# Router logits computed expert-major, biased per partition, and turned back through PSUM for top-k; some PE zeroing matmuls and waits moved

A Trainium2 kernel in raw Bass, reviewed for correctness before it was run.

## The reference

~~~python
import jax, jax.numpy as jnp
from jax import lax
import numpy as np
D_MODEL = 1024
BATCH = 1
SEQ = 256
DEPTH = 1
CHUNK = 64
WINDOW = 128
WINDOW_CHUNKS = WINDOW // CHUNK
HEAD_DIM = 64
N_Q_HEADS = D_MODEL // HEAD_DIM
N_KV_HEADS = 2
GQA_GROUP = N_Q_HEADS // N_KV_HEADS
ATTN_DIM = N_Q_HEADS * HEAD_DIM
KV_DIM = N_KV_HEADS * HEAD_DIM
POOL_WINDOWS = (2, 4, 8, 16)
N_POOL_GROUPS = len(POOL_WINDOWS)
POOL_DIM = D_MODEL // 2
POOL_GROUP_DIM = POOL_DIM // N_POOL_GROUPS
SPLITS = [ATTN_DIM, ATTN_DIM + KV_DIM, ATTN_DIM + 2 * KV_DIM,
          ATTN_DIM + 2 * KV_DIM + POOL_DIM, ATTN_DIM + 2 * KV_DIM + POOL_DIM + D_MODEL]
IN_DIM = ATTN_DIM + 2 * KV_DIM + POOL_DIM + 2 * D_MODEL
N_EXPERTS = 32
TOP_K = 4
D_FF = D_MODEL
SWIGLU_ALPHA = 1.702
SWIGLU_LIMIT = 7.0
MOE_BLOCK = 256
LN_EPS = 1e-5
DEEPNORM_ALPHA = (2 * DEPTH) ** 0.25
DEEPNORM_BETA = (8 * DEPTH) ** -0.25
NEG_INF = -1e30
kernel_name = "hybrid_swa_sink_pool_moe_deepnorm"
def layer_norm(x, g, b):
    xf = x.astype(jnp.float32)
    mu = jnp.mean(xf, axis=-1, keepdims=True)
    var = jnp.mean(jnp.square(xf - mu), axis=-1, keepdims=True)
    y = (xf - mu) * lax.rsqrt(var + LN_EPS) * g.astype(jnp.float32) + b.astype(jnp.float32)
    return y.astype(x.dtype)
def sliding_window_sink_attention(q, k, v, sinks):
    B, S = q.shape[0], q.shape[1]
    nc = S // CHUNK
    qc = q.reshape(B, nc, CHUNK, N_KV_HEADS, GQA_GROUP, HEAD_DIM)
    def band(t):
        t = t.reshape(B, nc, CHUNK, N_KV_HEADS, HEAD_DIM)
        t = jnp.pad(t, ((0, 0), (WINDOW_CHUNKS - 1, 0), (0, 0), (0, 0), (0, 0)))
        return jnp.concatenate([t[:, i:i + nc] for i in range(WINDOW_CHUNKS)], axis=2)
    kb, vb = band(k), band(v)
    scores = jnp.einsum('bnqhgd,bnkhd->bnhgqk', qc, kb,
                        preferred_element_type=jnp.float32) * (HEAD_DIM ** -0.5)
    key_chunk = (jnp.arange(nc)[:, None] - (WINDOW_CHUNKS - 1)
                 + jnp.arange(WINDOW_CHUNKS * CHUNK)[None, :] // CHUNK)
    valid = key_chunk >= 0
    scores = jnp.where(valid[None, :, None, None, None, :], scores, NEG_INF)
    sink = sinks.astype(jnp.float32).reshape(N_KV_HEADS, GQA_GROUP)[None, None, :, :, None, None]
    m = jnp.maximum(jnp.max(scores, axis=-1, keepdims=True), sink)
    p = jnp.exp(scores - m)
    denom = jnp.sum(p, axis=-1, keepdims=True) + jnp.exp(sink - m)
    probs = (p / denom).astype(v.dtype)
    o = jnp.einsum('bnhgqk,bnkhd->bnqhgd', probs, vb)
    return o.reshape(B, S, ATTN_DIM)
def multiscale_pool(u, w_mix, scale):
    B, S = u.shape[0], u.shape[1]
    uf = u.astype(jnp.float32).reshape(B, S, N_POOL_GROUPS, POOL_GROUP_DIM)
    pos1 = jnp.arange(1, S + 1)
    outs = []
    for g, w in enumerate(POOL_WINDOWS):
        ug = uf[:, :, g]
        csum = jnp.concatenate([jnp.zeros((B, w, POOL_GROUP_DIM), jnp.float32),
                                jnp.cumsum(ug, axis=1)], axis=1)
        window_sum = csum[:, w:] - csum[:, :S]
        count = jnp.minimum(pos1, w).astype(jnp.float32)[None, :, None]
        outs.append(window_sum / count - ug)
    r = jnp.stack(outs, axis=2).astype(u.dtype)
    y = jnp.einsum('bsgc,gcd->bsgd', r, w_mix).reshape(B, S, POOL_DIM)
    return y * scale
def hybrid_mixer(x, w_in, b_in, sinks, w_o_attn, w_pool_mix, pool_scale, w_o_pool, w_out):
    B, S, _ = x.shape
    proj = x @ w_in + b_in
    q, k, v, u, g_attn, g_pool = jnp.split(proj, SPLITS, axis=-1)
    q = q.reshape(B, S, N_Q_HEADS, HEAD_DIM)
    k = k.reshape(B, S, N_KV_HEADS, HEAD_DIM)
    v = v.reshape(B, S, N_KV_HEADS, HEAD_DIM)
    y_attn = sliding_window_sink_attention(q, k, v, sinks) @ w_o_attn
    y_pool = multiscale_pool(u, w_pool_mix, pool_scale) @ w_o_pool
    merged = jax.nn.sigmoid(g_attn) * y_attn + jax.nn.sigmoid(g_pool) * y_pool
    return merged @ w_out
def topk_moe(h, w_router, b_router, w_gu, b_gu, w_down, b_down):
    B, S, D = h.shape
    T = B * S
    n_assign = T * TOP_K
    n_blocks = -(-n_assign // MOE_BLOCK) + N_EXPERTS
    ht = h.reshape(T, D)
    logits = (ht @ w_router + b_router).astype(jnp.float32)
    top_v, top_e = lax.top_k(logits, TOP_K)
    gates = jax.nn.softmax(top_v, axis=-1)
    flat_e = top_e.reshape(-1)
    order = jnp.argsort(flat_e)
    sorted_e = flat_e[order]
    counts = jnp.bincount(flat_e, length=N_EXPERTS)
    padded = ((counts + MOE_BLOCK - 1) // MOE_BLOCK) * MOE_BLOCK
    pad_end = jnp.cumsum(padded)
    pad_start = pad_end - padded
    start = jnp.cumsum(counts) - counts
    rank = jnp.arange(n_assign) - start[sorted_e]
    dest = pad_start[sorted_e] + rank
    slot_tok = jnp.full((n_blocks * MOE_BLOCK,), T, jnp.int32).at[dest].set(
        (order // TOP_K).astype(jnp.int32))
    slot_gate = jnp.zeros((n_blocks * MOE_BLOCK,), jnp.float32).at[dest].set(
        gates.reshape(-1)[order])
    block_expert = jnp.minimum(
        jnp.searchsorted(pad_end // MOE_BLOCK, jnp.arange(n_blocks), side='right'),
        N_EXPERTS - 1).astype(jnp.int32)
    ht_pad = jnp.concatenate([ht, jnp.zeros((1, D), ht.dtype)], axis=0)
    def expert_block(args):
        e, tok = args
        xb = ht_pad[tok]
        gu = xb @ w_gu[e] + b_gu[e]
        gate = jnp.minimum(gu[:, :D_FF], SWIGLU_LIMIT)
        up = jnp.clip(gu[:, D_FF:], -SWIGLU_LIMIT, SWIGLU_LIMIT)
        act = (up + 1) * (gate * jax.nn.sigmoid(SWIGLU_ALPHA * gate))
        return act @ w_down[e] + b_down[e]
    ys = lax.map(expert_block, (block_expert, slot_tok.reshape(n_blocks, MOE_BLOCK)))
    ys = ys.reshape(-1, D).astype(jnp.float32) * slot_gate[:, None]
    out = jax.ops.segment_sum(ys, slot_tok, num_segments=T + 1)[:T]
    return out.astype(h.dtype).reshape(B, S, D)
def setup_inputs(seed: int = 0) -> dict:
    key = jax.random.key(seed)
    ks = jax.random.split(key, 20)
    L, D = DEPTH, D_MODEL
    nrm = lambda k, shape, s: jax.random.normal(k, shape, jnp.float32) * s
    return {
        "x": nrm(ks[0], (BATCH, SEQ, D), 1.0),
        "w_in": nrm(ks[1], (L, D, IN_DIM), D ** -0.5),
        "b_in": nrm(ks[2], (L, IN_DIM), 0.01),
        "sinks": nrm(ks[3], (L, N_Q_HEADS), 0.5),
        "w_o_attn": nrm(ks[4], (L, ATTN_DIM, D), ATTN_DIM ** -0.5),
        "w_pool_mix": nrm(ks[5], (L, N_POOL_GROUPS, POOL_GROUP_DIM, POOL_GROUP_DIM), POOL_GROUP_DIM ** -0.5),
        "pool_scale": 1.0 + nrm(ks[6], (L, POOL_DIM), 0.02),
        "w_o_pool": nrm(ks[7], (L, POOL_DIM, D), POOL_DIM ** -0.5),
        "w_out": nrm(ks[8], (L, D, D), DEEPNORM_BETA * D ** -0.5),
        "ln1_g": 1.0 + nrm(ks[9], (L, D), 0.02),
        "ln1_b": nrm(ks[10], (L, D), 0.02),
        "w_router": nrm(ks[11], (L, D, N_EXPERTS), D ** -0.5),
        "b_router": nrm(ks[12], (L, N_EXPERTS), 0.01),
        "w_gu": nrm(ks[13], (L, N_EXPERTS, D, 2 * D_FF), D ** -0.5),
        "b_gu": nrm(ks[14], (L, N_EXPERTS, 2 * D_FF), 0.01),
        "w_down": nrm(ks[15], (L, N_EXPERTS, D_FF, D), DEEPNORM_BETA * D_FF ** -0.5),
        "b_down": nrm(ks[16], (L, N_EXPERTS, D), 0.01),
        "ln2_g": 1.0 + nrm(ks[17], (L, D), 0.02),
        "ln2_b": nrm(ks[18], (L, D), 0.02),
    }
def reference(x, w_in, b_in, sinks, w_o_attn, w_pool_mix, pool_scale, w_o_pool, w_out,
              ln1_g, ln1_b, w_router, b_router, w_gu, b_gu, w_down, b_down, ln2_g, ln2_b):
    for l in range(DEPTH):
        h = hybrid_mixer(x, w_in[l], b_in[l], sinks[l], w_o_attn[l], w_pool_mix[l],
                         pool_scale[l], w_o_pool[l], w_out[l])
        x = layer_norm(DEEPNORM_ALPHA * x + h, ln1_g[l], ln1_b[l])
        h = topk_moe(x, w_router[l], b_router[l], w_gu[l], b_gu[l], w_down[l], b_down[l])
        x = layer_norm(DEEPNORM_ALPHA * x + h, ln2_g[l], ln2_b[l])
    return x
_drawn_inputs = setup_inputs
def setup_inputs(seed=0):
    import zlib
    import numpy as np
    out = dict(_drawn_inputs(seed))
    spreads = {}
    factors = {'b_in': 8.0,
     'sinks': 8.0,
     'pool_scale': 4.711,
     'b_router': 3.417,
     'b_gu': 8.0,
     'b_down': 8.0,
     'ln2_g': 2.872,
     'ln2_b': 2.903}
    for name, (base, spread) in spreads.items():
        noise = np.random.default_rng([zlib.crc32(name.encode()), seed]).standard_normal(out[name].shape)
        drawn = base * np.exp(spread * noise) if base else spread * noise
        out[name] = __import__('jax').numpy.asarray(drawn.astype(out[name].dtype))
    for name, factor in factors.items():
        out[name] = (out[name] * factor).astype(out[name].dtype)
    return out
~~~

## The kernel before

This version passed the check below.

Parts that the change does not touch are left out, as marked.

~~~python
from contextlib import ExitStack
import concourse.bass as bass
from concourse import mybir
F32 = mybir.dt.float32
BF16 = mybir.dt.bfloat16
I32 = mybir.dt.int32
U32 = mybir.dt.uint32
ALU = mybir.AluOpType
ACT = mybir.ActivationFunctionType
AX = mybir.AxisListType
P = 128
D = 1024
SEQ = 256
NT = SEQ // P
KD = D // P
CH = 64
HD = 64
NH = D // HD
NKV = 2
NG = 4
PAD = 16
NE = 32
TOPK = 4
F = D
CAP = 64
ROUNDS = SEQ // CAP
SLOTS = 12
GU_CHUNKS = KD
DN_CHUNKS = KD // 2
SLOT = 2 * D
ALPHA = 2 ** 0.25
EPS = 1e-5
NEG = -1e30
SW_ALPHA = 1.702
SW_LIMIT = 7.0
# ... lines 36 to 39 left out
TURNS = (["x0", "x1", "x2", "x3", "k", "v", "rows", "q0", "q1", "q2", "q3", "u0", "u1", "ga0"]
# ... lines 41 to 45 left out
assert len(TURNS) % 4 == 2
def turn(name):
    t = TURNS.index(name)
    return t % 4, t // 4
def build_layer(nc, x, w_in, b_in, sinks, w_o_attn, w_pool_mix, pool_scale, w_o_pool, w_out, ln1_g, ln1_b,
                w_router, b_router, w_gu, b_gu, w_down, b_down, ln2_g, ln2_b, out):
    ctx = ExitStack()
    with ctx:
        def sb(name, shape, dt=F32):
            return ctx.enter_context(nc.sbuf_tensor(name, shape, dt))
        def sem(name):
            return ctx.enter_context(nc.semaphore(name))
        ring = sb("ring", [P, SLOTS, SLOT])
        xs = sb("xs", [P, NT, D])
        feat = sb("feat", [P, KD, SEQ])
        qln = sb("qln", [P, 2 * D])
        small = sb("small", [P, SLOT])
        ur = sb("ur", [P, NG * (PAD + 2 * SEQ)])
        gates = sb("gates", [P, 2, KD, SEQ])
        probs = sb("probs", [P, NT, NH * P])
        work = sb("work", [P, 2 * NH * P])
        bias3 = sb("bias3", [3 * NE, 3 * D], BF16)
        sel3 = sb("sel3", [3 * NE, NE], BF16)
        one_e = sb("one_e", [3 * NE, 2, CAP], BF16)
        oT = sb("oT", [P, 2 * NG * (PAD + SEQ)])
        ident = sb("ident", [P, P])
        before = sb("before", [P, P], BF16)
        ones = sb("ones", [P, P], BF16)
        slot_no = sb("slot_no", [P, 2, CAP])
        zeros = sb("zeros", [P, 512], BF16)
        wrt = sb("wrt", [P, KD, NE])
        cols = sb("cols", [P, 33])
        sink_b = sb("sink_b", [P, NH])
        br_b = sb("br_b", [P, NE])
        inv_n = sb("inv_n", [P, PAD])
        smax = sb("smax", [P, NT, NH])
        ssum = sb("ssum", [P, NT, NH])
        sden = sb("sden", [P, NT, NH])
        stats = sb("stats", [P, NT, 2, 6])
        mv = sb("mv", [P, NT, 2])
        rstd = sb("rstd", [P, NT, 1])
        shift = sb("shift", [P, 1])
        logit = sb("logit", [P, NT, NE])
        top = sb("top", [P, NT, 8])
        topi = sb("topi", [P, NT, 8], U32)
        topf = sb("topf", [P, NT, TOPK])
        tex = sb("tex", [P, NT, TOPK])
        tsum = sb("tsum", [P, NT])
        chosen = sb("chosen", [P, NT, NE], BF16)
        gate1 = sb("gate1", [P, NT, NE])
        rank1 = sb("rank1", [P, NT, NE])
        rank_n = sb("rank_n", [P, NT, ROUNDS * NE + 2])
        gate_n = sb("gate_n", [P, NT, ROUNDS * NE])
        most = sb("most", [P, 1])
        most_i = sb("most_i", [P, 1], I32)
        qT = qln[:, :].rearrange("p (m s) -> p m s", m=KD)
        halves = (slice(0, 512), slice(512, D))
        ln_g, ln_b = qln[:, 0:D], qln[:, D:2 * D]
        uT = ur[:, 0:NG * (PAD + SEQ)].rearrange("p (g s) -> p g s", g=NG)
        rT = ur[:, NG * (PAD + SEQ):].rearrange("p (g s) -> p g s", g=NG)
        wmix = small[:, 0:512].rearrange("p (g n) -> p g n", g=NG)
        vs = small[:, 512:1024].rearrange("p (c n) -> p c n", c=4)
        kT = small[:, 1024:1536].rearrange("p (i s) -> p i s", i=NKV)
        bv = small[:, 1536:1664]
# ... lines 110 to 113 left out
        kv_w = work[:, 0:SLOT].rearrange("p (k n) -> p k n", k=KD)
        probsT = [work[:, t * NH * P:(t + 1) * NH * P].rearrange("p (h q) -> p h q", h=NH) for t in range(NT)]
        bias_raw = work[0:3 * NE, 0:3 * D]
        xg = work[:, 0:1024].rearrange("p (k i j) -> p k i j", k=KD, i=2)
        gate_c = work[:, 1024:1536]
        up_c = work[:, 1536:2048]
        sig = work[:, 2048:2560]
        actT = work[:, 2560:3072].rearrange("p (f h j) -> p f h j", f=4, h=2)
        spreadT = work[:, 3072:3584].rearrange("p (t h q) -> p t h q", t=NT, h=2)
        flat = feat[:, :, :].rearrange("p k s -> p (k s)")
        ye = [flat[:, h * 512:(h + 1) * 512] for h in range(2)]
        pick = work[:, 3840:4096].rearrange("p (t i j) -> p t i j", t=NT, i=2)
        spread = flat[:, 1024:1408].rearrange("p (t i j) -> p t i j", t=NT, i=3)
        hit, hitg = [a.rearrange("p (t s e) -> p t s e", t=NT, s=TOPK)
                     for a in (work[:, 3584:3840], flat[:, 1408:1664])]
        annex = ([probs[:, t, :] for t in range(NT)] + [small[:, :], ur[:, 0:SLOT], oT[:, 0:SLOT]]
                 + [gates[:, a, :, :].rearrange("p k s -> p (k s)") for a in range(2)])
        wide = ctx.enter_context(nc.psum_tensor("wide", [P, 4, 512], F32))
        bank = [ctx.enter_context(nc.psum_tensor(f"bank{i}", [P, 512], F32)) for i in range(4)]
        scores = wide[:, :, :].rearrange("p b (h k) -> p (b h) k", k=P)
        gate_ps, up_ps, down_ps, turn_ps = bank
        rank0_ps = bank[turn("logits0")[0]][:, NE:2 * NE]
        consts = sem("consts")
        x_in = [sem(f"x_in{c}") for c in range(4)]
        small_in = sem("small_in")
        late_in = sem("late_in")
        mix_in = {}
        bank_full = [sem(f"bank_full{i}") for i in range(4)]
        bank_free = [sem(f"bank_free{i}") for i in range(4)]
        mask_set = sem("mask_set")
        scores_ready = sem("scores_ready")
        scores_read = sem("scores_read")
        shifted = sem("shifted")
        exps_ready = sem("exps_ready")
        probs_ready = sem("probs_ready")
        pooled = sem("pooled")
        q_used = sem("q_used")
        merged = sem("merged")
        var_ready = sem("var_ready")
        std_ready = sem("std_ready")
        scale_ready = sem("scale_ready")
        pool_normed = sem("pool_normed")
        act_normed = sem("act_normed")
        scaled = sem("scaled")
        normed = sem("normed")
        ln1_in = sem("ln1_in")
        ln2_in = sem("ln2_in")
        v_moved = sem("v_moved")
        bias_in = sem("bias_in")
        pool_step = sem("pool_step")
        bias_split = sem("bias_split")
        k_moved = sem("k_moved")
        pick_first = sem("pick_first")
        rank0_done = sem("rank0_done")
        top_shift = sem("top_shift")
        top_exp = sem("top_exp")
        chosen_ready = sem("chosen_ready")
        flag_ready = sem("flag_ready")
        zeros_ready = sem("zeros_ready")
        dve_step = sem("dve_step")
        act_step = sem("act_step")
        slot_free = [sem(f"slot_free{i}") for i in range(SLOTS)]
        slot_full = [sem(f"slot_full{i}") for i in range(SLOTS)]
        annex_free = [sem(f"annex_free{i}") for i in range(len(annex))]
        annex_full = [sem(f"annex_full{i}") for i in range(len(annex))]
        pick_ready = sem("pick_ready")
        spread_ready = sem("spread_ready")
        one_ready = sem("one_ready")
        gathered = sem("gathered")
        xg_ready = sem("xg_ready")
        combined = sem("combined")
        gate_done = sem("gate_done")
        up_done = sem("up_done")
        gate_clamped = sem("gate_clamped")
# ... lines 188 to 203 left out
        MIX = ([f"q{j}" for j in range(4)] + ["u0", "u1"] + [f"ga{j}" for j in range(4)]
# ... lines 205 to 207 left out
        LAST = {name: {"op": f"yp{2 * int(name[-1]) + 1}", "oa": f"ya{name[-1]}", "wo": "h11"}.get(name[:2], name)
# ... lines 209 to 213 left out
        def _(sp):
# ... lines 215 to 220 left out
                             w_in_v[:, 4 * g:4 * g + 4, KV0:U0]).then_inc(mix_in[f"kv{g}"], 16)
            b = b_in[0]
            sp.dma_start(rows[0:9, :], b[0:KV0 + P].rearrange("(m c) -> m c", c=P)).then_inc(small_in, 16)
            sp.dma_start(rows[9:29, :], b[U0:].rearrange("(m c) -> m c", c=P)).then_inc(small_in, 16)
            sp.dma_start(rows[29:33, :], pool_scale[0].rearrange("(m c) -> m c", c=P)).then_inc(small_in, 16)
            sp.dma_start(bv[:, :], b[KV0 + P:U0].partition_broadcast(P)).then_inc(small_in, 16)
            sp.dma_start(sink_b[:, :], sinks[0].partition_broadcast(P)).then_inc(small_in, 16)
            woa = w_o_attn[0].rearrange("(k p) n -> p k n", p=P)
            wop = w_o_pool[0].rearrange("(k p) n -> p k n", p=P)
            wo = w_out[0].rearrange("(k p) n -> p k n", p=P)
            def wait_step(name):
                i, before_ = turn(name)
                sp.wait_ge(bank_full[i], before_ + 1)
            for i, name in enumerate(MIX):
                s, j = i % SLOTS, int(name[-1])
                if i >= SLOTS:
                    wait_step(LAST[MIX[s]])
                got = mix_in[name]
                if name == "u0":
                    sp.dma_start(wmix[:, :, :], w_pool_mix[0].rearrange("g c d -> c g d")).then_inc(late_in, 16)
                    sp.dma_start(wrt[:, :, :], w_router[0].rearrange("(k p) e -> p k e", p=P)).then_inc(late_in, 16)
                    sp.dma_start(br_b[:, :], b_router[0].partition_broadcast(P)).then_inc(late_in, 16)
                if name[0] == "q":
                    sp.dma_start(slot(s, k=KD), w_in_v[:, :, j * 256:(j + 1) * 256]).then_inc(got, 16)
                elif name[:2] in ("u0", "u1"):
                    sp.dma_start(slot(s, k=KD), w_in_v[:, :, U0 + j * 256:U0 + (j + 1) * 256]).then_inc(got, 16)
                elif name[:2] in ("ga", "gp"):
                    c0 = (GA0 if name[1] == "a" else GP0) + j * 256
                    sp.dma_start(slot(s, k=KD), w_in_v[:, :, c0:c0 + 256]).then_inc(got, 16)
                elif name[:2] == "op":
                    sp.dma_start(slot(s, k=NG), wop[:, :, j * 512:(j + 1) * 512]).then_inc(got, 16)
                elif name[:2] == "oa":
                    sp.dma_start(slot(s, k=KD), woa[:, :, j * 256:(j + 1) * 256]).then_inc(got, 16)
                else:
                    sp.dma_start(slot(s, k=2), wo[:, 2 * j:2 * j + 2, :]).then_inc(got, 16)
            sp.wait_ge(scores_ready, 2)
            sp.dma_start(ln_g, ln1_g[0].partition_broadcast(P)).then_inc(ln1_in, 16)
            sp.dma_start(ln_b, ln1_b[0].partition_broadcast(P)).then_inc(ln1_in, 16)
            wait_step("o11")
            for i in range(3):
                rows_ = slice(i * NE, (i + 1) * NE)
                sp.dma_start(bias_raw[rows_, 0:2 * D], b_gu[0]).then_inc(bias_in, 16)
                sp.dma_start(bias_raw[rows_, 2 * D:], b_down[0]).then_inc(bias_in, 16)
# ... lines 264 to 271 left out
            def load_first(q, e, chunks):
                for i in chunks:
                    sp.wait_ge(slot_free[i], q if i in front else 2 * q)
                    load_chunk(e, i, ring[:, i, :], slot_full[i])
            def load_second(q, e, chunks, fresh=False):
                for i in chunks:
                    if i in front:
# ... lines 279 to 334 left out
        def _(pool):
            pool.memset(ident[:, :], 0.0).then_inc(consts, 1)
            pool.memset(ones[:, :], 1.0).then_inc(consts, 1)
            pool.memset(sel3[:, :], 0.0).then_inc(consts, 1)
# ... lines 339 to 343 left out
            pool.memset(oT[:, :], 0.0).then_inc(consts, 1)
            pool.memset(zeros[:, :], 0.0).then_inc(consts, 1)
            pool.affine_select(out=before[:, :], in_=ones[:, :], compare_op=ALU.is_gt, fill=0.0, base=0,
                               pattern=[[1, P]], channel_multiplier=-1).then_inc(consts, 1)
            pool.iota(slot_no[:, :, :], pattern=[[0, 2], [1, CAP]], base=0, channel_multiplier=0,
                      allow_small_or_imprecise_dtypes=True).then_inc(consts, 1)
            pool.iota(inv_n[:, :], pattern=[[1, PAD]], base=1, channel_multiplier=0,
                      allow_small_or_imprecise_dtypes=True).then_inc(consts, 1)
            for i in range(3):
                pool.affine_select(out=sel3[:, :], in_=sel3[:, :], compare_op=ALU.not_equal, fill=1.0,
# ... lines 354 to 371 left out
            for i, cut in enumerate(halves):
                pool.wait_ge(act_normed, i + 1)
                pool.tensor_tensor(xs[:, 0, cut], xs[:, 0, cut], ln_g[:, cut], ALU.mult).then_inc(scaled, 1)
                pool.wait_ge(scaled, i + 1)
                pool.tensor_tensor(xs[:, 0, cut], xs[:, 0, cut], ln_b[:, cut], ALU.add).then_inc(pool_normed, 1)
        CONSTS = 14
        @block.scalar
        def _(act):
            def full(name):
                i, before_ = turn(name)
                act.wait_ge(bank_full[i], before_ + 1)
                return bank[i]
            def free(name):
                return bank_free[turn(name)[0]]
            def turn_x(c):
                t, g = c // 2, c % 2
                ps = full(f"x{c}")
                act.activation(feat[:, 4 * g:4 * g + 4, t * P:(t + 1) * P],
                               ps[:, :].rearrange("p (k s) -> p k s", k=4), ACT.Copy).then_inc(free(f"x{c}"), 1)
            turn_x(0)
            turn_x(2)
# ... lines 393 to 402 left out
            for j in range(4):
                ps = full(f"q{j}")
                if j == 0:
                    act.wait_ge(bank_free[turn("rows")[0]], turn("rows")[1] + 1)
                for i in range(2):
                    m = 2 * j + i
                    ins = act.activation(qT[:, m, :], ps[:, i * SEQ:(i + 1) * SEQ], ACT.Identity,
                                         bias=cols[:, m:m + 1])
                ins.then_inc(free(f"q{j}"), 1)
            for t in range(NT):
                act.wait_ge(shifted, t + 1)
                act.activation(probs[:, t, :], probs[:, t, :], ACT.Exp).then_inc(act_step, 1)
                act.activation(sden[:, t, :], sden[:, t, :], ACT.Exp).then_inc(exps_ready, 1)
            def sigmoid(a, j):
                name = f"g{'ap'[a]}{j}"
                ps = full(name)
                for i in range(2):
                    m = 2 * j + i
                    c = 13 + a * KD + m
                    ins = act.activation(gates[:, a, m, :], ps[:, i * SEQ:(i + 1) * SEQ], ACT.Sigmoid,
                                         bias=cols[:, c:c + 1])
                ins.then_inc(free(name), 1)
            def turn_probs(t):
                for c in (0, 2):
                    name = f"pt{t}{c}"
                    ps = full(name)
                    act.activation(probsT[t][:, 4 * c:4 * c + 4, :],
                                   ps[:, :].rearrange("p (h q) -> p h q", h=4), ACT.Copy).then_inc(free(name), 1)
            for j in range(4):
                sigmoid(0, j)
# ... lines 433 to 441 left out
            for t in range(NT):
                root(t)
                for g in range(2):
                    ps = full(f"t{2 * t + g}")
                    act.activation(feat[:, 4 * g:4 * g + 4, t * P:(t + 1) * P],
                                   ps[:, :].rearrange("p (k s) -> p k s", k=4),
                                   ACT.Copy).then_inc(free(f"t{2 * t + g}"), 1)
            act.wait_ge(normed, 2 * NT)
            act.dma_start(ln_g, ln2_g[0].partition_broadcast(P)).then_inc(ln2_in, 16)
            act.dma_start(ln_b, ln2_b[0].partition_broadcast(P)).then_inc(ln2_in, 16)
            act.wait_ge(top_shift, 1)
            act.activation(tex[:, :, :], tex[:, :, :], ACT.Exp).then_inc(top_exp, 1)
# ... lines 454 to 462 left out
            def take_rows(n, i):
                act.wait_ge(down_done, n + 1)
                part = slice(CAP * i, CAP * i + CAP)
                act.activation(ye[0][part, :], down_ps[part, :], ACT.Copy).then_inc(ye_ready, 1)
            def pair(q, more=True):
                take_sigmoid(2 * q)
                take_rows(2 * q, 0)
# ... lines 470 to 496 left out
        def _(pe):
# ... lines 498 to 515 left out
            for c in range(4):
                pe.wait_ge(bank_free[turn(f"x{c}")[0]], turn(f"x{c}")[1] + 1)
            for k in range(KD):
                if k % 4 == 0:
# ... lines 520 to 529 left out
            pe.wait_ge(small_in, 5 * 16)
            pe.transpose(ps[:, 0:33], rows[:, :], ident[0:33, 0:33]).then_inc(full("rows"), 1)
            def project(name, weight, rhs, ks):
                ps = take(name)
# ... lines 534 to 542 left out
            def score(t):
                if t == 0:
                    pe.wait_ge(mask_set, 1)
                    pe.wait_ge(k_moved, 2 * 16)
                    for name in ("k", "q0", "q1", "q2", "q3"):
                        pe.wait_ge(bank_free[turn(name)[0]], turn(name)[1] + 1)
                else:
                    pe.wait_ge(scores_read, 1)
# ... lines 551 to 571 left out
            def attend(t):
                pe.wait_ge(v_moved, 3 * 16)
                for c in range(4):
                    pe.wait_ge(bank_free[turn(f"pt{t}{c}")[0]], turn(f"pt{t}{c}")[1] + 1)
                for half in range(2):
                    c = 2 * t + half
# ... lines 578 to 592 left out
            for j in range(4):
                from_x(f"ga{j}")
            pe.wait_ge(late_in, 3 * 16)
            pe.wait_ge(pooled, NG)
            for j in range(2):
                ps = take(f"mix{j}")
                for i in range(2):
                    g = 2 * j + i
                    mm = pe.matmul(ps[:, i * SEQ:(i + 1) * SEQ], wmix[:, g, :], rT[:, g, :], start=True, stop=True)
                mm.then_inc(full(f"mix{j}"), 1)
            for t in range(NT):
# ... lines 604 to 607 left out
            for j in range(2):
                pe.wait_ge(bank_free[turn(f"mix{j}")[0]], turn(f"mix{j}")[1] + 1)
            for j in range(4):
                s = MIX.index(f"op{j // 2}") % SLOTS
# ... lines 612 to 614 left out
                        lambda k: uT[:, k, PAD:PAD + SEQ], NG)
            for t in range(NT):
                for half in range(2):
                    pe.wait_ge(bank_free[turn(f"o{t}{half}")[0]], turn(f"o{t}{half}")[1] + 1)
            for j in range(4):
                s = MIX.index(f"oa{j}") % SLOTS
                pe.wait_ge(mix_in[f"oa{j}"], 16)
                project(f"ya{j}", lambda k, i: slot(s, k=KD)[:, k, i * P:(i + 1) * P],
                        lambda k: o_heads[:, k, :], KD)
            for t in range(NT):
                for half in range(2):
                    name = f"h{t}{half}"
                    ps = take(name)
                    for k in range(KD):
                        pe.wait_ge(merged, k // 2 + 1)
                        pe.wait_ge(mix_in[f"wo{k // 2}"], 16)
                        s = MIX.index(f"wo{k // 2}") % SLOTS
                        mm = pe.matmul(ps[:, :], feat[:, k, t * P:(t + 1) * P],
                                       slot(s, k=2)[:, k % 2, half * 512:(half + 1) * 512],
                                       start=(k == 0), stop=(k == KD - 1))
                    mm.then_inc(full(name), 1)
            for i in range(4):
                pe.matmul(wide[:, i, :], zeros[:, 0:P], zeros[:, :], start=True, stop=False, skip_group_check=True)
            def turn_normed(t):
                for c in (2 * t, 2 * t + 1):
                    pe.wait_ge(normed, c + 1)
                    ps = take(f"t{c}")
                    for k in range(4):
                        kk = 4 * (c % 2) + k
                        mm = pe.transpose(ps[:, k * P:(k + 1) * P], xs[:, t, kk * P:(kk + 1) * P], ident[:, :])
                    mm.then_inc(full(f"t{c}"), 1)
            def logits(t):
                ps = take(f"logits{t}")
                for c in (2 * t, 2 * t + 1):
                    pe.wait_ge(bank_free[turn(f"t{c}")[0]], turn(f"t{c}")[1] + 1)
                for k in range(KD):
                    mm = pe.matmul(ps[:, 0:NE], feat[:, k, t * P:(t + 1) * P], wrt[:, k, :],
                                   start=(k == 0), stop=(k == KD - 1))
                mm.then_inc(full(f"logits{t}"), 1)
            turn_normed(0)
            logits(0)
            turn_normed(1)
            pe.wait_ge(chosen_ready, 1)
            pe.matmul(rank0_ps, before[:, :], chosen[:, 0, :], start=True, stop=True).then_inc(rank0_done, 1)
            logits(1)
            pe.wait_ge(pick_first, 1)
            for name in ("t2", "t3"):
                pe.wait_ge(bank_free[turn(name)[0]], turn(name)[1] + 1)
            for ps in (down_ps, turn_ps):
                pe.matmul(ps[:, :], zeros[:, 0:P], zeros[:, :], start=True, stop=False, skip_group_check=True)
            def gather_first(t, ks):
                for k in ks:
                    mm = pe.matmul((turn_ps, down_ps)[k // 4][:, (k % 4) * P:(k % 4 + 1) * P],
                                   xs[:, t, k * P:(k + 1) * P], pick[:, t, :, :],
                                   start=False, stop=(t == NT - 1), skip_group_check=True)
                    if t == NT - 1 and k % 4 == 3:
                        mm.then_inc(gathered, 1)
            gather_first(0, range(KD // 2))
            pe.wait_ge(chosen_ready, 2)
            ps = take("rank1")
            pe.matmul(ps[:, 0:NE], ones[:, :], chosen[:, 0, :], start=True, stop=False)
            pe.matmul(ps[:, 0:NE], before[:, :], chosen[:, 1, :], start=False, stop=True)
            pe.matmul(ps[:, NE:2 * NE], ones[:, :], chosen[:, 0, :], start=True, stop=False)
            pe.matmul(ps[:, NE:2 * NE], ones[:, :], chosen[:, 1, :], start=False,
                      stop=True).then_inc(full("rank1"), 1)
            gather_first(0, range(KD // 2, KD))
            pe.wait_ge(pick_ready, 1)
            gather_first(1, range(KD))
            def gather(q):
                pe.wait_ge(pick_ready, q + 1)
                for k in range(KD):
                    for t in range(NT):
# ... lines 687 to 691 left out
            def combine(t, half, stop):
                return pe.matmul(wide[:, 2 * t + half, :], spreadT[:, t, half, :], ye[half],
                                 start=False, stop=stop, skip_group_check=True)
            def gate_up(n, i, spot):
                pieces = [(ps, half, (2 * c + half) * 512) for c, ps in enumerate((gate_ps, up_ps)) for half in range(2)]
# ... lines 697 to 700 left out
                for piece in pieces[:3]:
                    bias(piece, True)
                for k in range(GU_CHUNKS):
                    w, got, count, freed = spot(k)
# ... lines 705 to 711 left out
                    mm.then_inc(freed, 1)
                bias(pieces[3], False).then_inc(up_done, 1)
            def turn_act(n):
                pe.wait_ge(act_ready, n + 1)
# ... lines 716 to 718 left out
            def down(n, i, spot):
# ... lines 720 to 728 left out
                for k in range(KD):
# ... lines 730 to 737 left out
                    if k % 2:
                        mm.then_inc(freed, 1)
                bias(1, False).then_inc(down_done, 1)
            def first_spot(q):
                return lambda c: (ring[:, c, :], slot_full[c], 16 * (q + 1 if c < len(annex) else 2 * q + 1),
                                  slot_free[c])
            def second_spot(q):
                return lambda c: ((annex[c], annex_full[c], 16 * (q + 1), annex_free[c]) if c < len(annex) else
                                  (ring[:, c, :], slot_full[c], 16 * (2 * q + 2), slot_free[c]))
            def pair(q, more=True):
                n = 2 * q
                first, second = first_spot(q), second_spot(q)
# ... lines 750 to 792 left out
            for t in range(NT):
                for half in range(2):
                    combine(t, half, True).then_inc(moe_done, 1)
        @block.vector
        def _(dve):
# ... lines 798 to 802 left out
            def full(name):
                i, before_ = turn(name)
                dve.wait_ge(bank_full[i], before_ + 1)
                return bank[i]
            def free(name):
                return bank_free[turn(name)[0]]
            dve.memset(scores[0:CH, :, 0:CH], NEG).then_inc(mask_set, 1)
            for c in (1, 3):
                t, g = c // 2, c % 2
                ps = full(f"x{c}")
                dve.tensor_copy(feat[:, 4 * g:4 * g + 4, t * P:(t + 1) * P],
                                ps[:, :].rearrange("p (k s) -> p k s", k=4)).then_inc(free(f"x{c}"), 1)
            dve.wait_ge(consts, CONSTS)
            then(dve.reciprocal(inv_n[:, :], inv_n[:, :]))
            dve.wait_ge(small_in, 5 * 16)
            ps = full("v")
            dve.tensor_tensor(vs[:, 1::2, :], ps[:, 0:2 * P].rearrange("p (c n) -> p c n", c=2),
                              bv[:, :].unsqueeze(1).to_broadcast([P, 2, P]), ALU.add).then_inc(free("v"), 1)
            ps = full("rows")
            dve.tensor_copy(cols[:, :], ps[:, 0:33]).then_inc(free("rows"), 1)
            dve.wait_ge(free("rows"), turn("rows")[1] + 1)
            ps = full("k")
            dve.tensor_scalar(kT[:, 0, :], ps[:, 0:SEQ], cols[:, 8:9], None, ALU.add).then_inc(free("k"), 1)
            def softmax_shift(t):
                dve.wait_ge(scores_ready, t + 1)
# ... lines 828 to 850 left out
            for j in range(2):
                ps = full(f"u{j}")
                for i in range(2):
                    g = 2 * j + i
                    ins = dve.tensor_scalar(uT[:, g, PAD:], ps[:, i * SEQ:(i + 1) * SEQ], cols[:, 9 + g:10 + g],
                                            None, ALU.add)
                ins.then_inc(free(f"u{j}"), 1)
            dve.wait_ge(free("u1"), turn("u1")[1] + 1)
            softmax_shift(1)
            softmax_norm(0)
# ... lines 861 to 878 left out
            for j in range(2):
                ps = full(f"mix{j}")
                for i in range(2):
                    g = 2 * j + i
                    ins = dve.tensor_scalar(uT[:, g, PAD:], ps[:, i * SEQ:(i + 1) * SEQ], cols[:, 29 + g:30 + g],
                                            None, ALU.mult)
                ins.then_inc(free(f"mix{j}"), 1)
            def turn_probs(t):
                for c in (1, 3):
                    name = f"pt{t}{c}"
                    ps = full(name)
                    dve.tensor_copy(probsT[t][:, 4 * c:4 * c + 4, :],
                                    ps[:, :].rearrange("p (h q) -> p h q", h=4)).then_inc(free(name), 1)
            def take_attended(t):
                for half in range(2):
# ... lines 894 to 896 left out
                    dve.tensor_copy(o_heads[:, :, c * CH:(c + 1) * CH],
                                    ps[:, :].rearrange("p (m q) -> p m q", m=KD)).then_inc(free(name), 1)
            for t in range(NT):
                turn_probs(t)
                take_attended(t)
            for a, branch in ((1, "yp"), (0, "ya")):
                for j in range(4):
                    name = f"{branch}{j}"
                    ps = full(name)
                    gname = f"g{'ap'[a]}{j}"
                    dve.wait_ge(free(gname), turn(gname)[1] + 1)
                    g = gates[:, a, 2 * j:2 * j + 2, :]
                    dve.tensor_tensor(g, g, ps[:, :].rearrange("p (i s) -> p i s", i=2),
                                      ALU.mult).then_inc(free(name), 1)
                    if a == 0:
                        dve.wait_ge(free(name), turn(name)[1] + 1)
                        dve.tensor_tensor(feat[:, 2 * j:2 * j + 2, :], g, gates[:, 1, 2 * j:2 * j + 2, :],
                                          ALU.add).then_inc(merged, 1)
            def add_residual(t, half, part):
                z = xs[:, t, halves[half]]
                then(dve.scalar_tensor_tensor(out=z, in0=z, scalar=ALPHA, in1=part, op0=ALU.mult, op1=ALU.add))
            def moments(t, half):
                then(dve.bn_stats(stats[:, t, half, :], xs[:, t, halves[half]]))
            def variance(t):
                then(dve.bn_aggr(mv[:, t, :], stats[:, t, :, :]))
                dve.tensor_scalar(rstd[:, t, :], mv[:, t, 1:2], EPS, None, ALU.add).then_inc(var_ready, 1)
            def center(t, cut):
                then(dve.scalar_tensor_tensor(out=xs[:, t, cut], in0=xs[:, t, cut], scalar=mv[:, t, 0:1],
                                              in1=ln_g[:, cut], op0=ALU.subtract, op1=ALU.mult))
            def invert(i):
                dve.wait_ge(std_ready, i + 1)
                then(dve.reciprocal(rstd[:, i % NT, :], rstd[:, i % NT, :]))
            def scale(t, cut):
                dve.scalar_tensor_tensor(out=xs[:, t, cut], in0=xs[:, t, cut], scalar=rstd[:, t, :], in1=ln_b[:, cut],
                                         op0=ALU.mult, op1=ALU.add).then_inc(normed, 1)
            for t in range(NT):
                for half in range(2):
                    add_residual(t, half, full(f"h{t}{half}")[:, :])
                    dve.sem_inc(free(f"h{t}{half}"), 1)
                    moments(t, half)
                variance(t)
                dve.wait_ge(ln1_in, 2 * 16)
                center(t, slice(0, D))
                invert(t)
                for half in halves:
                    scale(t, half)
            dve.wait_ge(late_in, 3 * 16)
            expert_no = slot_no[:, 0, 0:NE]
            def choose(t):
                ps = full(f"logits{t}")
                dve.tensor_tensor(logit[:, t, :], ps[:, 0:NE], br_b[:, :], ALU.add).then_inc(free(f"logits{t}"), 1)
                dve.wait_ge(free(f"logits{t}"), turn(f"logits{t}")[1] + 1)
                then(dve.max(top[:, t, :], logit[:, t, :]))
                then(dve.max_index(topi[:, t, :], top[:, t, :], logit[:, t, :]))
                then(dve.tensor_copy(topf[:, t, :], topi[:, t, 0:TOPK]))
                then(dve.tensor_tensor(hit[:, t, :, :], expert_no.unsqueeze(1).to_broadcast([P, TOPK, NE]),
                                       topf[:, t, :].unsqueeze(2).to_broadcast([P, TOPK, NE]), ALU.is_equal))
                then(dve.tensor_reduce(rank1[:, t, :], hit[:, t, :, :].rearrange("p s e -> p e s"), AX.X, ALU.add))
                dve.tensor_copy(chosen[:, t, :], rank1[:, t, :]).then_inc(chosen_ready, 1)
            def pick_tile(q, t):
                for i in range(2):
                    ins = dve.tensor_scalar(pick[:, t, i, :], slot_no[:, 0, :],
                                            rank_n[:, t, bass.ds(2 * q + i, 1)], None, ALU.is_equal)
                return ins
            def place(t, ranks):
                then(dve.scalar_tensor_tensor(out=rank1[:, t, :], in0=ranks, scalar=1.0, in1=rank1[:, t, :],
                                              op0=ALU.add, op1=ALU.mult))
                then(dve.tensor_scalar(rank_n[:, t, 0:NE], rank1[:, t, :], 1.0, None, ALU.subtract))
            def choose_one(e):
                for i in range(2):
                    ins = dve.tensor_copy(one_e[:, i, :], sel3[:, bass.ds(e + i, 1)].to_broadcast([3 * NE, CAP]))
                ins.then_inc(one_ready, 1)
            choose(0)
            dve.wait_ge(rank0_done, 1)
            place(0, rank0_ps)
            pick_tile(0, 0).then_inc(pick_first, 1)
            choose_one(0)
            choose(1)
# ... lines 975 to 977 left out
            dve.wait_ge(zeros_ready, 3)
            dve.sem_inc(ye_ready, 1)
            dve.sem_inc(ye2_ready, 1)
            dve.sem_inc(spreadT_ready, 1)
            ps = full("rank1")
            place(1, ps[:, 0:NE])
            dve.tensor_reduce(most[:, :], ps[:, NE:2 * NE], AX.X, ALU.max).then_inc(dve_step, 1)
            done[0] += 1
            pick_tile(0, 1).then_inc(pick_ready, 1)
# ... lines 987 to 1009 left out
            def swiglu(n):
                dve.wait_ge(gate_done, n + 1)
                dve.tensor_scalar(gate_c, gate_ps[:, :], SW_LIMIT, None, ALU.min).then_inc(gate_clamped, 1)
                dve.wait_ge(up_done, n + 1)
                dve.tensor_scalar(up_c, up_ps[:, :], -SW_LIMIT, SW_LIMIT, ALU.max, ALU.min).then_inc(up_clamped, 1)
                dve.wait_ge(gate_clamped, n + 1)
                dve.wait_ge(up_clamped, n + 1)
# ... lines 1017 to 1022 left out
                dve.tensor_copy(actT, turn_ps[:, :].rearrange("p (f h j) -> p f h j", f=4, h=2)).then_inc(actT_ready, 1)
            def pair(q, e, starting=False):
                if not starting:
                    dve.wait_ge(down_done, 2 * q)
# ... lines 1027 to 1066 left out
INS = ["x", "w_in", "b_in", "sinks", "w_o_attn", "w_pool_mix", "pool_scale", "w_o_pool", "w_out", "ln1_g", "ln1_b",
       "w_router", "b_router", "w_gu", "b_gu", "w_down", "b_down", "ln2_g", "ln2_b"]
def kernel(**inputs):
# ... lines 1070 to 1074 left out
    for name in INS:
        a = np.ascontiguousarray(inputs[name])
        arrays[f"in_{name}_dram"] = a
        args.append(nc.dram_tensor(f"in_{name}_dram", a.shape, mybir.dt.from_np(a.dtype), kind="ExternalInput").ap())
    args.append(nc.dram_tensor("out_dram", (1, SEQ, D), F32, kind="ExternalOutput").ap())
# ... lines 1080 to 1083 left out
~~~

## The change

The router matmul now keeps the narrow router weight stationary and streams the 128 tokens, so the logits arrive as [experts, tokens]. The bias is added from a [32, 1] column while VectorE moves the logits to SBUF. PE transposes the tile back into a spare column range of the same bank, and `max` and `max_index` read it there. The zeroing matmuls for `wide` and for the two gather banks move to places where PE would otherwise wait, and `pick_first` is awaited only just before the gather.

~~~diff
--- before.py
+++ after.py
@@ -75,18 +75,18 @@
         zeros = sb("zeros", [P, 512], BF16)
         wrt = sb("wrt", [P, KD, NE])
         cols = sb("cols", [P, 33])
         sink_b = sb("sink_b", [P, NH])
-        br_b = sb("br_b", [P, NE])
+        br_col = sb("br_col", [NE, 1])
         inv_n = sb("inv_n", [P, PAD])
         smax = sb("smax", [P, NT, NH])
         ssum = sb("ssum", [P, NT, NH])
         sden = sb("sden", [P, NT, NH])
         stats = sb("stats", [P, NT, 2, 6])
         mv = sb("mv", [P, NT, 2])
         rstd = sb("rstd", [P, NT, 1])
         shift = sb("shift", [P, 1])
-        logit = sb("logit", [P, NT, NE])
+        logitT = sb("logitT", [NE, NT, P])
         top = sb("top", [P, NT, 8])
         topi = sb("topi", [P, NT, 8], U32)
         topf = sb("topf", [P, NT, TOPK])
         tex = sb("tex", [P, NT, TOPK])
@@ -131,8 +131,9 @@
         wide = ctx.enter_context(nc.psum_tensor("wide", [P, 4, 512], F32))
         bank = [ctx.enter_context(nc.psum_tensor(f"bank{i}", [P, 512], F32)) for i in range(4)]
         scores = wide[:, :, :].rearrange("p b (h k) -> p (b h) k", k=P)
         gate_ps, up_ps, down_ps, turn_ps = bank
+        logit_ps = [bank[turn(f"logits{t}")[0]][:, P:P + NE] for t in range(NT)]
         rank0_ps = bank[turn("logits0")[0]][:, NE:2 * NE]
         consts = sem("consts")
         x_in = [sem(f"x_in{c}") for c in range(4)]
         small_in = sem("small_in")
@@ -162,8 +163,10 @@
         bias_in = sem("bias_in")
         pool_step = sem("pool_step")
         bias_split = sem("bias_split")
         k_moved = sem("k_moved")
+        logitT_ready = sem("logitT_ready")
+        logit_turned = sem("logit_turned")
         pick_first = sem("pick_first")
         rank0_done = sem("rank0_done")
         top_shift = sem("top_shift")
         top_exp = sem("top_exp")
@@ -238,9 +241,9 @@
                 got = mix_in[name]
                 if name == "u0":
                     sp.dma_start(wmix[:, :, :], w_pool_mix[0].rearrange("g c d -> c g d")).then_inc(late_in, 16)
                     sp.dma_start(wrt[:, :, :], w_router[0].rearrange("(k p) e -> p k e", p=P)).then_inc(late_in, 16)
-                    sp.dma_start(br_b[:, :], b_router[0].partition_broadcast(P)).then_inc(late_in, 16)
+                    sp.dma_start(br_col[:, :], b_router[0].rearrange("(e i) -> e i", i=1)).then_inc(late_in, 16)
                 if name[0] == "q":
                     sp.dma_start(slot(s, k=KD), w_in_v[:, :, j * 256:(j + 1) * 256]).then_inc(got, 16)
                 elif name[:2] in ("u0", "u1"):
                     sp.dma_start(slot(s, k=KD), w_in_v[:, :, U0 + j * 256:U0 + (j + 1) * 256]).then_inc(got, 16)
@@ -632,10 +635,8 @@
                         mm = pe.matmul(ps[:, :], feat[:, k, t * P:(t + 1) * P],
                                        slot(s, k=2)[:, k % 2, half * 512:(half + 1) * 512],
                                        start=(k == 0), stop=(k == KD - 1))
                     mm.then_inc(full(name), 1)
-            for i in range(4):
-                pe.matmul(wide[:, i, :], zeros[:, 0:P], zeros[:, :], start=True, stop=False, skip_group_check=True)
             def turn_normed(t):
                 for c in (2 * t, 2 * t + 1):
                     pe.wait_ge(normed, c + 1)
                     ps = take(f"t{c}")
@@ -647,22 +648,29 @@
                 ps = take(f"logits{t}")
                 for c in (2 * t, 2 * t + 1):
                     pe.wait_ge(bank_free[turn(f"t{c}")[0]], turn(f"t{c}")[1] + 1)
                 for k in range(KD):
-                    mm = pe.matmul(ps[:, 0:NE], feat[:, k, t * P:(t + 1) * P], wrt[:, k, :],
+                    mm = pe.matmul(ps[0:NE, 0:P], wrt[:, k, :], feat[:, k, t * P:(t + 1) * P],
                                    start=(k == 0), stop=(k == KD - 1))
                 mm.then_inc(full(f"logits{t}"), 1)
+            def turn_logits(t):
+                pe.wait_ge(logitT_ready, t + 1)
+                pe.transpose(logit_ps[t], logitT[:, t, :], ident[0:NE, 0:NE]).then_inc(logit_turned, 1)
             turn_normed(0)
+            for i in range(4):
+                pe.matmul(wide[:, i, :], zeros[:, 0:P], zeros[:, :], start=True, stop=False, skip_group_check=True)
             logits(0)
+            turn_logits(0)
             turn_normed(1)
             pe.wait_ge(chosen_ready, 1)
             pe.matmul(rank0_ps, before[:, :], chosen[:, 0, :], start=True, stop=True).then_inc(rank0_done, 1)
             logits(1)
-            pe.wait_ge(pick_first, 1)
             for name in ("t2", "t3"):
                 pe.wait_ge(bank_free[turn(name)[0]], turn(name)[1] + 1)
             for ps in (down_ps, turn_ps):
                 pe.matmul(ps[:, :], zeros[:, 0:P], zeros[:, :], start=True, stop=False, skip_group_check=True)
+            turn_logits(1)
+            pe.wait_ge(pick_first, 1)
             def gather_first(t, ks):
                 for k in ks:
                     mm = pe.matmul((turn_ps, down_ps)[k // 4][:, (k % 4) * P:(k % 4 + 1) * P],
                                    xs[:, t, k * P:(k + 1) * P], pick[:, t, :, :],
@@ -943,12 +951,13 @@
             dve.wait_ge(late_in, 3 * 16)
             expert_no = slot_no[:, 0, 0:NE]
             def choose(t):
                 ps = full(f"logits{t}")
-                dve.tensor_tensor(logit[:, t, :], ps[:, 0:NE], br_b[:, :], ALU.add).then_inc(free(f"logits{t}"), 1)
-                dve.wait_ge(free(f"logits{t}"), turn(f"logits{t}")[1] + 1)
-                then(dve.max(top[:, t, :], logit[:, t, :]))
-                then(dve.max_index(topi[:, t, :], top[:, t, :], logit[:, t, :]))
+                dve.tensor_scalar(logitT[:, t, :], ps[0:NE, 0:P], br_col[:, :], None, ALU.add).then_inc(logitT_ready, 1)
+                dve.wait_ge(logit_turned, t + 1)
+                then(dve.max(top[:, t, :], logit_ps[t]))
+                then(dve.max_index(topi[:, t, :], top[:, t, :], logit_ps[t]))
+                dve.sem_inc(free(f"logits{t}"), 1)
                 then(dve.tensor_copy(topf[:, t, :], topi[:, t, 0:TOPK]))
                 then(dve.tensor_tensor(hit[:, t, :, :], expert_no.unsqueeze(1).to_broadcast([P, TOPK, NE]),
                                        topf[:, t, :].unsqueeze(2).to_broadcast([P, TOPK, NE]), ALU.is_equal))
                 then(dve.tensor_reduce(rank1[:, t, :], hit[:, t, :, :].rearrange("p s e -> p e s"), AX.X, ALU.add))
~~~

## The check

The check is the build for the chip, then a run in the instruction-level simulator with its race detector on. The run must end, and the outputs must be finite and agree with the reference within bounds. The ways it can end:

A. it passes
B. a data race: two accesses to the same memory (SBUF, PSUM or DRAM) that nothing orders, a PSUM bank conflict among them
C. a semaphore race: a wait that different increments can meet, or an increment or clear that is not ordered with a wait and can change what the wait sees
D. deadlock or hang: instructions wait on each other for ever, whether the build finds the cycle, the simulator stops, or the run times out
E. NaN or inf turns up in an output or on the way
F. wrong values: finite, but they differ from the reference by more than the check allows
G. a read of memory that was never written or still holds another tile's data, or an access out of bounds
H. the build refuses the kernel: no space, an operand or instruction that the hardware rules do not allow, or a check of the builder such as low-precision accumulation
I. the chip stops the program with an error

## The review, before the run

**Banks.** TURNS is partly hidden. PE takes turns in the order t0, t1, logits0, t2, t3, logits1, rank1. With `len(TURNS) % 4 == 2` and rank1 last, these fall on banks 3, 0, 1, 2, 3, 0, 1. That agrees with zeroing `down_ps` and `turn_ps` (banks 2 and 3) after t2 and t3 are freed.

**Bank 1 (logits0, rank0, rank1).**
- PE writes [0:32, 0:128]. VectorE reads it after `full("logits0")`.
- The transpose into columns 128:160 waits for `logitT_ready` ≥ 1, which that read's instruction increments.
- VectorE waits for `logit_turned` ≥ 1 before `max`.
- `rank0_ps` (columns 32:64) overlaps old logits on partitions 0–31. PE writes it only after `chosen_ready` ≥ 1, which follows both PSUM reads.
- While VectorE reads `logit_ps[0]`, PE is in `turn_normed(1)` on banks 2 and 3, or waiting.
- rank1 needs the logits0 free, `pick_first` (after `place(0, rank0_ps)`) and `chosen_ready` ≥ 2.

**Bank 0 (t1, logits1, later `gate_ps`).**
- `take("logits1")` needs t1 freed by ScalarE.
- The transpose follows `logitT_ready` ≥ 2.
- During `max` and `max_index`, PE works in bank 3, then stops at `chosen_ready` ≥ 2.
- Later gate matmuls come after that wait, so they cannot hit the read.

**Banks 2 and 3.** Zeroing no longer waits for `pick_first`. Their last readers are ScalarE's t2/t3 copies, and both `bank_free` waits remain. `pick` is SBUF, and `pick_first` still precedes `gather_first`.

**`wide`.** Its zeroing moves later in PE order but still precedes every `combine`. The score readers were finished long before.

**Counts and deadlock.** `logitT_ready` and `logit_turned` each rise once per tile, against waits of t + 1. Each logits turn still frees its bank exactly once, now through `dve.sem_inc` after `then(dve.max_index(...))`. This is the pattern already used for the h turns.

PE's wait for `logitT_ready` ≥ 2 needs VectorE to pass `rank0_done`, which PE issued earlier. VectorE's `full("logits1")` is also issued before that wait. There is no cycle.

**Written-bits.** The logits group is closed before the transpose reuses its bank. rank0 and rank1 use `start=True`. The groups open under `skip_group_check=True` are in other banks. No open sum is cleared under the rule in the Trainium skill's "PSUM — Partial Sum Buffer".

**Shapes.** `wrt[:, k, :]` [128, 32] against `feat` [128, 128] gives [32, 128]. The transpose of [32, 128] with `ident[0:NE, 0:NE]` gives [128, 32], the same form as the existing `rows` transpose. All is fp32. `max_index` has only one PSUM tensor input. `logitT` and `logit_ps` are fully written before being read.

**DMA.** The `br_col` load replaces `br_b` one for one, so `late_in` still reaches 48, and VectorE waits for it. Its innermost dimension has one element per partition: 32 four-byte pieces, inefficient but in bounds. A builder objection to so small a run is a slight risk.

**SBUF space.** The listed tensors came to about 211,488 bytes per partition. `br_b` to `br_col` saves 124 bytes, and `logit` (256) to `logitT` (1,024) adds 768, giving 212,132. The Trainium skill's "SBUF — State Buffer" puts about 208 KiB, or 212,992 bytes, at a kernel's disposal. With 32-byte padding the sum is about 212,352, leaving roughly 640 bytes. This margin deserves the least trust, since builder constants could also draw on it.

**Numerics.** The products and bias addition are the same. A different rounding could flip a near-tie in top-4, but across 256 tokens that is unlikely.

**Feat reuse.** Visible VectorE writes into the feat alias come after `full("logits1")`, as before.

Chances: A 87%, B 3%, C 1%, D 1%, E 0.5%, F 2%, G 0.5%, H 4.5%, I 0.5%.
Forecast: A.

## The result

The version passed the check.

## Why

The passing run shows that the whole version holds under this check. It does not show why each place holds. That comes from the code below, and every slip named is not run.

**The order on the turned-back logits.** The chain for tile t has four links:
- PE's matmul into `ps[0:NE, 0:P]` raises `full(f"logits{t}")`.
- VectorE's `tensor_scalar` reads it, writes `logitT[:, t, :]` and raises `logitT_ready` to t + 1.
- PE waits `pe.wait_ge(logitT_ready, t + 1)`, transposes into `logit_ps[t]` and raises `logit_turned`.
- VectorE waits `dve.wait_ge(logit_turned, t + 1)` before `dve.max`.

`logitT_ready` and `logit_turned` each rise once per tile. Each tile has its own part of `logitT`, so nothing there is reused. Without the `logitT_ready` wait, PE would read SBUF that VectorE may not yet have written, and would write a PSUM bank that VectorE may still be reading.

**When the bank is released.** The old bias addition freed the bank. Now `max` and `max_index` still read PSUM, so the increment moved to `dve.sem_inc(free(f"logits{t}"), 1)` after `then(dve.max_index(...))`. The body of `then` is not printed; the increment marks a finished read only if `then` waits for its instruction to complete. The h turns already use `then` followed by `sem_inc` in the same way. Had the increment stayed on the first read, the bank would have counted as free during both later reads.

**rank0 beside the old logits.** `rank0_ps` is columns 32 to 63 of the logits0 bank and now overlaps the expert-major logits on partitions 0–31. PE writes it after `pe.wait_ge(chosen_ready, 1)`. VectorE raises that semaphore at the end of `choose(0)`, after its last read of the logits in that bank.

**No cycle at tile 0.** PE waits in `turn_logits(0)` before `turn_normed(1)`.
- VectorE must first finish the layer norm of both tiles, because `choose(0)` follows that loop.
- For tile 1 it needs `std_ready`, which `root`, whose body is not printed, is taken to raise. In ScalarE's order, `root(1)` comes after the t0 and t1 copies.
- Those copies need `turn_normed(0)`, which PE has already issued.
- Nothing VectorE needs before raising `logitT_ready` depends on `turn_normed(1)`.

**No cycle at tile 1.** `turn_logits(1)` stands before `pe.wait_ge(chosen_ready, 2)` in PE's order. Were they swapped, PE would wait for an increment at the end of `choose(1)` while VectorE waited inside `choose(1)` for `logit_turned`: a deadlock.

**The moved zeroing and the moved wait.** `down_ps` and `turn_ps` are zeroed after the `bank_free` waits for t2 and t3, which cover ScalarE's copies. `pick_first` guards `pick`, and it still comes before `gather_first`. It also still comes before `take("rank1")`, so `place(0, rank0_ps)` has read its data. The zeroing of `wide` is still ahead of `combine` in PE's order.

**Accumulation state.** The logits group is closed before the transpose touches its bank, and rank0 and rank1 begin with `start=True`. The sums left open by the zeroing matmuls are in other banks.

**Top-k.** `max` and `max_index` both read `logit_ps[t]`, so values and indices come from the same bits.

**Space.** The named SBUF tensors rise from 211,488 to 212,132 bytes per partition. The build accepted it.

**What stays open.** The bank numbers rest on a partly hidden `TURNS`. With `len(TURNS) % 4 == 2` and the turns taken in PE's order with rank1 last, logits0 falls on bank 1, t2 and t3 on banks 2 and 3, and logits1 on bank 0. The run does not print this. Nor does it print how far the outputs lie from the bounds, or whether the change saves time.

## On a chip

The Trainium skill's "PSUM — Partial Sum Buffer" says two engines touching one bank and quadrant at once raise an error on the chip and can corrupt data; by the printed code, with the bank numbers inferred above, semaphores keep PE and VectorE apart in the logits banks, but no chip run is shown. Whether the PE's fp32 logits on silicon break every near-tie in the top four as the simulator did is also not run.

## The review in hindsight

The forecast was right. The deciding step was following each logits bank from the matmul through the bias read, the transpose, `max` and `max_index` to its release. The review closed the new overlap between `rank0_ps` and the old logits with `chosen_ready`. It also checked that zeroing banks 2 and 3 no longer needs `pick_first`.

One gap is real. "There is no cycle" was argued only for tile 1. The change also makes PE wait in `turn_logits(0)` before `turn_normed(1)`, while VectorE's tile-1 layer norm needs ScalarE's `root(1)`, which stands behind ScalarE's t0 and t1 copies. The printed loops close this path, but the review did not walk it.

The place it trusted least, SBUF space, was worked out in numbers. The sum of 212,132 bytes agrees with the declarations, and the build accepted the tensors.

## What to carry to other kernels

When a value that was read once from PSUM is instead sent back into the same bank and read there again, move the bank's release behind the completion of the new last read, and check every other matmul that uses columns of that bank. When a new wait is put into an in-order engine's stream, list what the other engines need before they can raise that semaphore, and check that whatever of it comes from the waiting engine, directly or through a third engine, was issued earlier; do this for each tile, the first included. When a wait is moved later, name every buffer it guarded and find what guards each one now.
